# A change to a kernel

A Trainium2 kernel in raw Bass. Each change is traced through the code before it is run; then its result is given, and at the end why.

## The inputs

From the reference program:

~~~python
D_MODEL = 1024
BATCH = 1
SEQ = 1024
DEPTH = 1
N_ATTN_HEADS = 8
HEAD_DIM = 64
ATTN_WIDTH = N_ATTN_HEADS * HEAD_DIM
CONV_GROUPS = 8
CONV_WIDTH = 512
CONV_K = 3
D_FF = 4 * D_MODEL
PLE_DIM = 256
Q_BLOCK = 128
EPS = 1e-6
SPLIT_SIZES = (ATTN_WIDTH, ATTN_WIDTH, ATTN_WIDTH, CONV_WIDTH, CONV_WIDTH, CONV_WIDTH, D_MODEL, D_MODEL)
SPLIT_POINTS = tuple(int(v) for v in np.cumsum(SPLIT_SIZES)[:-1])
D_IN = sum(SPLIT_SIZES)
DEPTH_2 = 2
N_MEM = 256
BLOCK_Q = 128
MIX_WIDTH = D_MODEL
MEM_WIDTH = D_MODEL // 4
MAIN_WIDTH = MIX_WIDTH - MEM_WIDTH
MEM_HEADS = 4
MEM_DIM = MEM_WIDTH // MEM_HEADS
MLA_V = 64
MLA_HEADS = MAIN_WIDTH // MLA_V
MLA_NOPE = 64
MLA_ROPE = 32
MLA_QK = MLA_NOPE + MLA_ROPE
Q_LORA = 384
KV_LORA = 256
ROPE_THETA = 10000.0
MAX_POS_OFFSET = 4096
FOX_DIM = 64
FOX_HEADS = MAIN_WIDTH // FOX_DIM
N_A = (DEPTH_2 + 1) // 2
N_B = DEPTH_2 // 2
A_IN = Q_LORA + KV_LORA + MLA_ROPE + MEM_WIDTH + MIX_WIDTH
_drawn_inputs = setup_inputs
def setup_inputs(seed=0):
    out = dict(first_inputs(seed))
    for name, value in second_inputs(seed + 1).items():
        if name != "x":
            out[name + "_2"] = value
    return out
def setup_inputs(seed=0):
    import zlib
    import numpy as np
    out = dict(_drawn_inputs(seed))
    spreads = {}
    factors = {'g_ple': 8.0,
     'norm_pre_2': 5.145,
     'norm_post_2': 7.744,
     'mem_norm_2': 8.0,
     'q_norm_a_2': 8.0,
     'kv_norm_a_2': 8.0}
    for name, (base, spread) in spreads.items():
        noise = np.random.default_rng([zlib.crc32(name.encode()), seed]).standard_normal(out[name].shape)
        drawn = base * np.exp(spread * noise) if base else spread * noise
        out[name] = __import__('jax').numpy.asarray(drawn.astype(out[name].dtype))
    for name, factor in factors.items():
        out[name] = (out[name] * factor).astype(out[name].dtype)
    return out
~~~

## The kernel

This version passes the check below. Parts that the changes do not touch are left out, as marked.

~~~python
from contextlib import ExitStack
import numpy as np
import concourse.bass as bass
from concourse import mybir
F32 = mybir.dt.float32
F32R = mybir.dt.float32r
I32 = mybir.dt.int32
ALU = mybir.AluOpType
ACT = mybir.ActivationFunctionType
AX = mybir.AxisListType
P = 128
S = 1024
D = 1024
KT = D // P
HALF = 512
N_MEM = 256
EPS = 1e-6
SB_PAIRS = 4
# ... lines 19 to 22 left out
FOX_PAIRS = 6
MAIN_TILES = 6
# ... lines 25 to 29 left out
C_ID, C_ONE, C_TRI, C_REST = 0, 128, 256, 384
C_MASK01, C_CAP, C_NEG = 512, 768, 1024
# ... lines 32 to 34 left out
N_CONST = 1554
# ... lines 36 to 47 left out
class Tally:
    def __init__(self):
        self.counts = {}
    def now(self, what):
        return self.counts.get(what if isinstance(what, str) else id(what), 0)
    def take(self, what, k=1):
        before = self.now(what)
        self.counts[what if isinstance(what, str) else id(what)] = before + k
# ... lines 56 to 62 stand in the diff
    def sem(name):
        return ctx.enter_context(nc.semaphore(name))
    con = sb("con", [P, N_CONST], F32)
    vec = sb("vec", [P, N_VEC], F32)
    tri_r = sb("tri_r", [P, P], F32R)
    rest_r = sb("rest_r", [P, P], F32R)
    id_r = sb("id_r", [P, P], F32R)
    neg_r = sb("neg_r", [P, 2, 256], F32R)
    zero_r = sb("zero_r", [P, P], F32R)
    neg_flat = neg_r[:, :, :].rearrange("p a b -> p (a b)")
# ... lines 73 to 81 left out
    hh = sb("hh", [P, KT, S], F32R)
    hl = sb("hl", [P, KT, S], F32R)
# ... lines 84 to 87 left out
    def at(unit, name, shape, dt, extra=0):
        with ExitStack() as s:
            if unit or extra:
                s.enter_context(nc.sbuf_tensor(name + "_below", [P, unit * UNIT // 4 + extra // 4], F32))
            t = s.enter_context(nc.sbuf_tensor(name, shape, dt))
        return t
    assert region + UNITS * UNIT <= nc.sbuf_usable_end, (region, nc.sbuf_usable_end)
    gate_t = z_t
    ident, ones = con[:, C_ID:C_ID + P], con[:, C_ONE:C_ONE + P]
    x_t = at(0, "x_t", [P, KT, S], F32)
    y_t = at(8, "y_t", [P, KT, S], F32)
# ... lines 99 to 114 stand in the diff
    cv = at(19, "cv", [P, S], F32)
    mix_t = at(16, "mix_t", [P, KT, S], F32)
# ... lines 117 to 126 left out
    km_h = [at(18 + 2 * i, f"km_h{i}", [P, 2, N_MEM], F32R) for i in range(2)]
    km_l = [at(18 + 2 * i, f"km_l{i}", [P, 2, N_MEM], F32R, 2048) for i in range(2)]
# ... lines 129 to 143 left out
    trig = at(18, "trig", [P, S], F32)
# ... lines 145 to 151 stand in the diff
    a_base, a_head, b_all = at(1, "a_base", [P, S], F32), at(2, "a_head", [P, S], F32R), at(3, "b_all", [P, S], F32R)
    fx, fe, fone = at(12, "fx", [P, S], F32), at(13, "fe", [P, S], F32), at(14, "fone", [P, S], F32)
    y_h, y_l = at(0, "y_h", [P, KT, S], F32R), at(8, "y_l", [P, KT, S], F32R)
    gt = [at(16 + i, f"gt{i}", [P, S], F32) for i in range(2)]
    go = [at(22 + i, f"go{i}", [P, S], F32) for i in range(4)]
    ps = ctx.enter_context(nc.psum_tensor("ps", [P, 2, S], F32))
    aux = ctx.enter_context(nc.psum_tensor("aux", [P, 2, HALF], F32))
    ob = ctx.enter_context(nc.psum_tensor("ob", [P, 2, HALF], F32))
    init_in, x_in, p_in, m_in, pos_in, xold_in = map(sem, ("init_in", "x_in", "p_in", "m_in", "pos_in", "xold_in"))
    raw_in, out_in = [sem(f"raw_in{i}") for i in range(2)], [sem(f"out_in{i}") for i in range(4)]
    ot_out, spill_done, end_out = map(sem, ("ot_out", "spill_done", "end_out"))
    w_high, w_split, slab_begun, work_done = map(sem, ("w_high", "w_split", "slab_begun", "work_done"))
    work_free = [sem(f"work_free{i}") for i in range(2)]
    act_end, dve_end, act_chain, dve_chain = map(sem, ("act_end", "dve_end", "act_chain", "dve_chain"))
    const_ready = sem("const_ready")
    high_ready, tile_ready, tile_split = map(sem, ("high_ready", "tile_ready", "tile_split"))
    sq_ready, sq_used, rt_ready, diag_ready = map(sem, ("sq_ready", "sq_used", "rt_ready", "diag_ready"))
    nt_ready, nh_ready, norm_ready = map(sem, ("nt_ready", "nh_ready", "norm_ready"))
    upd_ready, final_ready = map(sem, ("upd_ready", "final_ready"))
# ... lines 171 to 176 stand in the diff
    ahead_ready, fox_ready = map(sem, ("ahead_ready", "fox_ready"))
    gate_out, gate_in = [sem(f"gate_out{i}") for i in range(2)], sem("gate_in")
    block = ctx.enter_context(nc.Block())
    def barrier(eng, t, me):
        eng.drain().then_inc(me, 1)
        n = t.next("end")
# ... lines 183 to 193 stand in the diff
        for n in range(4 * heads + 1):
            h, c = divmod(n, 4)
# ... lines 196 to 199 left out
    MEMORY = ({(1, 0): "q"}, 2)
    LATENT = ({(0, 0): "q", (0, 1): "kv", (0, 2): "vt"}, 1)
    FOX = ({(0, 0): "q", (0, 1): "k", (1, 0): "v", (1, 1): "vt"}, 2)
# ... lines 203 to 205 left out
    def _(sp):
# ... lines 207 to 242 left out
    def _(pe):
        t = Tally()
        def work():
            w = t.take("work")
            if w >= 2:
                pe.wait_ge(work_free[w % 2], w // 2)
            return w, w % 2
        def evacuated(w):
            pe.wait_ge(work_free[w % 2], w // 2 + 1)
# ... lines 252 to 256 left out
        def proj(w, sl, ks, rh, rl, n=S, ready=None):
# ... lines 258 to 269 left out
        def product(ks, rh, rl, n=S, ready=None, sl=None):
            sl = slab() if sl is None else sl
            w, slot = work()
            proj(slot, sl, ks, rh, rl, n, ready)
            return w
        def transposes(src, n):
            w, slot = work()
            for j in range(n):
                m = pe.transpose(ps[:, slot, j * P:(j + 1) * P], src[:, j * P:(j + 1) * P], ident)
            m.then_inc(work_done, 1)
            return w
        def norm_stats(ktiles, n):
# ... lines 282 to 291 left out
            m.then_inc(work_done, 1)
# ... lines 293 to 295 left out
        pe.wait_ge(init_in, 32)
# ... lines 297 to 361 stand in the diff
        for m in range(KT):
# ... lines 363 to 369 stand in the diff
        def from_split(ktiles):
            base = t.take(tile_split, ktiles)
            return lambda i: pe.wait_ge(tile_split, base + i + 1)
        ready = from_split(KT)
# ... lines 374 to 377 left out
        ready = norm_tiles(KT)
# ... lines 379 to 394 left out
        ready = from_split(2)
# ... lines 396 to 404 left out
        ready = norm_tiles(KT)
        for layer in range(2):
# ... lines 407 to 414 left out
        ready = norm_tiles(KT)
        def attend(heads, pieces, project, q_of, k_of, v_of, rows, keys_of, causal, bias=None):
# ... lines 417 to 482 left out
                    project(piece, following)
# ... lines 484 to 490 stand in the diff
            for m in range(KT):
                product(range(KT), hh, hl)
# ... lines 493 to 498 left out
        for _ in range(5):
# ... lines 500 to 516 left out
        for piece in ("q", "kv", "vt"):
# ... lines 518 to 523 left out
        ready = norm_tiles(KT)
        memory_attention(1, ready)
        product(range(KT), hh, hl)
        def fox_piece(piece, pair):
# ... lines 528 to 530 left out
            else:
# ... lines 532 to 538 stand in the diff
        output()
        assert t.now("slab") == TOTAL_SLABS, (t.now("slab"), TOTAL_SLABS)
    vcol = lambda c, rows=slice(0, P): vec[rows, c:c + 1]
    ccol = lambda c, rows=slice(0, P): con[rows, c:c + 1]
    LO, HI = slice(0, 64), slice(64, P)
    @block.scalar
    def _(act):
        t = Tally()
        def work():
            w = t.take("work")
            act.wait_ge(work_done, w + 1)
            return w, w % 2
        def skip(n=1):
            t.take("work", n)
        def evacuated(w):
            act.wait_ge(work_free[w % 2], w // 2 + 1)
        def chain(ins):
            ins.then_inc(act_chain, 1)
            act.wait_ge(act_chain, t.next(act_chain))
        def copy(out_, in_, scale=1.0):
            return act.activation(out_, in_, ACT.Copy, scale=scale)
        def take_out(dst, func=ACT.Copy, n=S, **kw):
            w, slot = work()
            act.activation(dst, ps[:, slot, 0:n], func, **kw).then_inc(work_free[slot], 1)
            return w
        def norm_stats(src, ktiles, n, d, ready=None):
# ... lines 565 to 572 left out
            act.activation(rt[:, 0:n // P], ps[:, slot, 0:n // P], ACT.Sqrt, bias=ccol(C_EPS), scale=1.0 / d).then_inc(rt_ready, 1)
            skip()
        def norm_tiles(ktiles, n, dst):
            for k in range(ktiles):
                act.wait_ge(nt_ready, t.next(nt_ready))
                copy(dst[:, k, :], nt[k % 2][:, 0:n]).then_inc(nh_ready, 1)
# ... lines 579 to 585 stand in the diff
        act.wait_ge(init_in, 32)
        act.wait_ge(x_in, 16 * KT)
# ... lines 588 to 635 stand in the diff
            w = t.take("work")
            evacuated(w)
            copy(c_h[:, j, :], cv[:, :]).then_inc(high_ready, 1)
# ... lines 639 to 695 left out
        for layer in range(2):
# ... lines 697 to 706 left out
        def attend(heads, pieces, project, keys_of, tile_of):
            def turned():
                g = t.take("pt")
                act.wait_ge(pt_done, g + 1)
                copy(pt_h[g % 2][:, :], aux[:, g % 2, :]).then_inc(pth_ready, 1)
            for now, before, piece, following in attention_steps(heads, pieces):
                groups = keys_of(before % 4) // 256 if before is not None else 0
                for i in range(2):
                    if i < groups:
                        turned()
                    if now is not None:
                        keys = keys_of(now % 4)
                        w = t.take("work")
                        j = (2 * now + i) % 4
                        act.wait_ge(nm_ready, t.next(nm_ready))
                        act.activation(prob[now % 2][i][:, 0:keys], ps[:, w % 2, 0:keys], ACT.Exp, bias=nm[:, j:j + 1],
                                       scale=1.0, accum_out=rsum[:, j:j + 1]).then_inc(work_free[w % 2], 1)
                for _ in range(2, groups):
                    turned()
                if before is not None:
                    h, c = divmod(before, 4)
                    rows = (LO, HI)[h % 2]
                    o = t.take("oa")
                    act.wait_ge(oa_done, o + 1)
                    if c == 0 and h % 2 == 0:
                        if t.now(ot_out) > 0:
                            act.wait_ge(ot_out, t.now(ot_out))
                    copy(ot[rows, c * 256:(c + 1) * 256], ob[0:64, o % 2, 0:256]).then_inc(oa_taken, 1)
                    if c == 3 and h % 2 == 1:
                        act.wait_ge(oa_taken, t.now("oa"))
                        act.dma_start(spill_out[tile_of(h // 2)], ot[:, :]).then_inc(ot_out, 16)
                        t.take(ot_out, 16)
# ... lines 739 to 746 stand in the diff
                    act.wait_ge(gate_out[m % 2], 16 * (m // 2))
                w = take_out(gt[m % 2][:, :], ACT.Silu)
                evacuated(w)
                act.dma_start(spill_gate[m], gt[m % 2][:, :]).then_inc(gate_out[m % 2], 16)
# ... lines 751 to 822 left out
        for piece in ("q", "kv", "vt"):
# ... lines 824 to 826 left out
        ready = updated()
# ... lines 828 to 833 left out
        w, slot = work()
        act.preload_act_table_set("natural_log_exp_and_others")
        act.activation(fx[:, :], ps[:, slot, :], ACT.Identity, bias=vcol(V_BF)).then_inc(work_free[slot], 1)
        evacuated(w)
        chain(act.activation(fe[:, :], fx[:, :], ACT.Abs))
        chain(act.activation(fe[:, :], fe[:, :], ACT.Exp, scale=-1.0))
# ... lines 840 to 846 stand in the diff
            elif piece == "v":
                take_out(fvt[:, :])
            else:
                w, slot = work()
                copy(vf[pair % 2][0][:, :, :], ps[:, slot, :].rearrange("p (k f) -> p k f", k=8)).then_inc(high_ready, 1)
        act.wait_ge(fox_ready, 1)
        for piece in ("q", "k", "v", "vt"):
# ... lines 854 to 857 left out
    def _(dve):
        t = Tally()
        def work():
            w = t.take("work")
            dve.wait_ge(work_done, w + 1)
            return w, w % 2
        def skip(n=1):
            t.take("work", n)
        def evacuated(w):
            dve.wait_ge(work_free[w % 2], w // 2 + 1)
# ... lines 868 to 870 left out
        def chain(ins):
            dve.wait_ge(dve_chain, link(ins))
        def low(dst, src, hi):
            return dve.tensor_tensor(dst, src, hi.bitcast(F32), ALU.subtract)
        def low_out(dst, hi, slot_src, slot):
            dve.wait_ge(high_ready, t.next(high_ready))
            low(dst, slot_src, hi).then_inc(work_free[slot], 1)
# ... lines 878 to 909 left out
        def update(ysrc, xsrc, dst, gain, ready=upd_ready):
            w, slot = norm_stats(KT, S)
            before = None
            for k in range(KT + 1):
                if k < KT:
                    now = link(dve.scalar_tensor_tensor(out=ysrc[:, k, :], in0=ysrc[:, k, :], scalar=vcol(gain + k),
                                                        in1=ps[:, slot, :], op0=ALU.mult, op1=ALU.mult))
                if k > 0:
                    dve.wait_ge(dve_chain, before)
                    dve.tensor_tensor(dst[:, k - 1, :], xsrc[:, k - 1, :], ysrc[:, k - 1, :], ALU.add).then_inc(ready, 1)
                before = now
            dve.drain().then_inc(work_free[slot], 1)
        def zero_pads(pads):
            for q in pads:
# ... lines 924 to 930 stand in the diff
                i = dve.scalar_tensor_tensor(out=q_low[rows, h, :], in0=ps[rows, slot, :], scalar=SCALE_64,
                                             in1=q_high[rows, h, :].bitcast(F32), op0=ALU.mult, op1=ALU.subtract)
            i.then_inc(work_free[slot], 1)
        dve.wait_ge(init_in, 32)
        for dst, c in ((tri_r, C_TRI), (rest_r, C_REST), (id_r, C_ID)):
# ... lines 936 to 1001 stand in the diff
            w2, slot = work()
            evacuated(w)
            dve.tensor_tensor(cu[:, 2:2 + S], ps[:, slot, :], cc[:, :], ALU.mult).then_inc(work_free[slot], 1)
# ... lines 1005 to 1068 left out
        for layer in range(2):
# ... lines 1070 to 1079 left out
        def attend(heads, pieces, project, keys_of, forget=False):
# ... lines 1081 to 1101 left out
            for now, before, piece, following in attention_steps(heads, pieces):
# ... lines 1103 to 1114 left out
                    if i + 2 < groups:
                        turned()
# ... lines 1117 to 1124 stand in the diff
            if not gates_here:
                dve.wait_ge(gate_in, 16)
# ... lines 1127 to 1140 left out
        def rope(slot, dst):
            chain(dve.tensor_tensor(dst[64:96, :], ps[64:96, slot, :], trig[64:96, :], ALU.mult))
# ... lines 1143 to 1149 stand in the diff
        a0, a1, a2 = (a[HI, :] for a in ang)
        chain(dve.tensor_copy(a0, posi[HI, :]))
# ... lines 1152 to 1157 left out
        c1 = 6.28125
# ... lines 1159 to 1167 left out
        w, slot = work()
# ... lines 1169 to 1192 left out
        for piece in ("q", "kv", "vt"):
            latent_piece(piece, 0)
        attend(MLA_HEADS, LATENT, latent_piece, lambda c: (c + 1) * 256)
# ... lines 1196 to 1202 stand in the diff
        dve.wait_ge(ln_ready, t.next(ln_ready))
        chain(dve.scalar_tensor_tensor(out=fe[:, :], in0=fx[:, :], scalar=0.0, in1=fe[:, :], op0=ALU.min, op1=ALU.subtract))
        chain(dve.tensor_tensor_scan(out=fx[:, :], data0=fone[:, :], data1=fe[:, :], initial=0.0, op0=ALU.mult, op1=ALU.add))
        chain(dve.tensor_copy(b_all[:, :], fx[:, :]))
        chain(dve.tensor_copy(a_base[0:32, :], b_all[0:32, :].bitcast(F32)))
        chain(dve.tensor_tensor(a_base[32:64, :], fx[32:64, :], b_all[32:64, :].bitcast(F32), ALU.subtract))
# ... lines 1209 to 1220 stand in the diff
            elif piece == "v":
                skip()
# ... lines 1223 to 1226 left out
        for piece in ("q", "k", "v", "vt"):
# ... lines 1228 to 1236 left out
    for at, a, b in cols:
# ... lines 1238 to 1243 left out
    for pair in range(SB_PAIRS):
# ... lines 1245 to 1261 left out
    for layer in range(2):
# ... lines 1263 to 1274 left out
    for pair in range(FOX_PAIRS):
# ... lines 1276 to 1281 left out
    for at, g in gains:
# ... lines 1283 to 1291 left out
    before = i[:, None] < i[None, :]
# ... lines 1293 to 1311 left out
def kernel(**inputs):
# ... lines 1313 to 1315 left out
    arrays = {
# ... lines 1317 to 1327 left out
        "pos": np.ascontiguousarray(a["positions_2"][0]),
    }
# ... lines 1330 to 1335 stand in the diff
    program(nc, *args)
    r = run_bass_kernel_spmd(nc, [arrays], core_ids=[0])
    return np.ascontiguousarray(r.results[0]["out_t"].T)[None]
~~~

## The check

Each version is built for the chip and then run in the instruction-level simulator with its race detector on. The run must end, and the outputs must be finite and agree with the reference within bounds. A version can fail by a data race, a semaphore race, a deadlock, NaN or inf, wrong values, a read of memory that it has not written, or a refusal by the build. The simulator fills memory that was never written with NaN and refuses most reads of bytes that still belong to an earlier tile.

## Change 1, to the kernel above

~~~diff
--- before.py
+++ after.py
@@ -56,7 +56,7 @@
         return before
     def next(self, what, k=1):
         return self.take(what, k) + k
-def program(nc, wall, vecs, consts, xt, pt, memt, pos, spill_x, spill_out, spill_gate, out):
+def program(nc, wall, vecs, consts, xt, pt, memt, pos, spill_x, spill_o, spill_out, spill_gate, out):
     ctx = ExitStack()
     def sb(name, shape, dt):
         return ctx.enter_context(nc.sbuf_tensor(name, shape, dt))
@@ -99,16 +99,20 @@
     sq = [at(22 + i, f"sq{i}", [P, S], F32) for i in range(2)]
     nt = [at(24 + i, f"nt{i}", [P, S], F32) for i in range(2)]
     acc = at(26, "acc", [P, S], F32)
-    o_h, o_l = at(0, "o_h", [P, 4, S], F32R), at(4, "o_l", [P, 4, S], F32R)
-    qp_h, qp_l = at(8, "qp_h", [P, 2, S], F32R), at(10, "qp_l", [P, 2, S], F32R)
-    k_h, k_l = at(12, "k_h", [P, S], F32R), at(13, "k_l", [P, S], F32R)
-    vp_h, vp_l = at(14, "vp_h", [P, 2, 8, P], F32R), at(16, "vp_l", [P, 2, 8, P], F32R)
-    zb = [at(18 + i, f"zb{i}", [P, 2, HALF], F32) for i in range(2)]
-    eb = at(20, "eb", [P, 2, HALF], F32)
-    vt = at(20, "vt", [P, S], F32)
-    sp_h = [at(21 + i, f"sp_h{i}", [P, 2, HALF], F32R) for i in range(2)]
-    sp_l = [at(23 + i, f"sp_l{i}", [P, 2, HALF], F32R) for i in range(2)]
-    pw_h, pw_l = at(25, "pw_h", [P, 2, HALF], F32R), at(26, "pw_l", [P, 2, HALF], F32R)
+    pads = [(at(8 + 4 * i, f"qp_h{i}", [P, 2, S], F32R), at(10 + 4 * i, f"qp_l{i}", [P, 2, S], F32R)) for i in range(2)]
+    ks = [(at(2 + 2 * i, f"k_h{i}", [P, S], F32R), at(3 + 2 * i, f"k_l{i}", [P, S], F32R)) for i in range(2)]
+    vs = [(at(u, f"v_h{u}", [P, 8, P], F32R), at(u + 1, f"v_l{u}", [P, 8, P], F32R)) for u in (6, 16)]
+    vts = [at(u, f"vt{u}", [P, S], F32) for u in (6, 16)]
+    op = at(0, "op", [P, 2, S], F32R)
+    op_h, op_l = op[:, 0, :], op[:, 1, :]
+    zb = [at(18 + i, f"zb{i}", [P, 2, HALF], F32) for i in range(3)]
+    pw_l = [at(18 + i, f"pw_l{i}", [P, 2, HALF], F32R) for i in range(3)]
+    eb = [at(21 + i, f"eb{i}", [P, 2, HALF], F32) for i in range(3)]
+    sp_l = [at(21 + i, f"sp_l{i}", [P, 2, HALF], F32R) for i in range(3)]
+    sp_h = [at(24 + i, f"sp_h{i}", [P, 2, HALF], F32R) for i in range(2)]
+    pw_h = at(26, "pw_h", [P, 2, HALF], F32R)
+    o_all = at(0, "o_all", [P, 2, 4, S], F32R)
+    o_h, o_l = o_all[:, 0, :, :], o_all[:, 1, :, :]
     c_h, c_l = at(8, "c_h", [P, 4, S], F32R), at(12, "c_l", [P, 4, S], F32R)
     cc = at(16, "cc", [P, S], F32)
     cu = at(17, "cu", [P, 2 + S], F32)
@@ -145,7 +149,6 @@
     qf = at(19, "qf", [P, S], F32)
     ang = [at(22 + i, f"ang{i}", [P, S], F32) for i in range(3)]
     posi = at(25, "posi", [P, S], I32)
-    qf_pad = ((qp_h, qp_l), (at(12, "qp2_h", [P, 2, S], F32R), at(14, "qp2_l", [P, 2, S], F32R)))
     kf = [(at(4 + 2 * i, f"kf_h{i}", [P, S], F32R), at(5 + 2 * i, f"kf_l{i}", [P, S], F32R)) for i in range(2)]
     vf = [(at(18 + 2 * i, f"vf_h{i}", [P, 8, P], F32R), at(19 + 2 * i, f"vf_l{i}", [P, 8, P], F32R)) for i in range(2)]
     fvt = at(0, "fvt", [P, S], F32)
@@ -171,6 +174,8 @@
     ln_ready, sp_ready, sph_ready, spl_ready = map(sem, ("ln_ready", "sp_ready", "sph_ready", "spl_ready"))
     tri_done, d_ready, pwh_ready, pwl_ready = map(sem, ("tri_done", "d_ready", "pwh_ready", "pwl_ready"))
     av_done, oh_ready, o_ready = map(sem, ("av_done", "oh_ready", "o_ready"))
+    abs_ready, ea_ready, pw_ready, rest_done = map(sem, ("abs_ready", "ea_ready", "pw_ready", "rest_done"))
+    op_left, o_in = map(sem, ("op_left", "o_in"))
     nm_ready, p_ready, pn_ready, pt_done = map(sem, ("nm_ready", "p_ready", "pn_ready", "pt_done"))
     pth_ready, ptl_ready, oa_done, oa_taken = map(sem, ("pth_ready", "ptl_ready", "oa_done", "oa_taken"))
     table_ready, sin_ready, qn_ready, rope_ready = map(sem, ("table_ready", "sin_ready", "qn_ready", "rope_ready"))
@@ -183,11 +188,32 @@
         eng.wait_ge(act_end, n)
         eng.wait_ge(dve_end, n)
     SB_UNITS = []
-    for chunk in range(2):
-        for kb in range(4 * chunk + 3, -1, -1):
-            first = min(max(kb * P - chunk * HALF, 0), HALF - 256)
-            SB_UNITS.append((chunk, kb, first, HALF - first))
+    for pair in range(SB_PAIRS):
+        for chunk in range(2):
+            for kb in range(4 * chunk + 3, -1, -1):
+                first = min(max(kb * P - chunk * HALF, 0), HALF - 256)
+                SB_UNITS.append((pair, chunk, kb, first, HALF - first))
     NU = len(SB_UNITS)
+    SB_PIECES = {2: "q", 4: "k", 6: "v", 8: "vt"}
+    def sb_piece(step):
+        if 0 <= step < NU:
+            pair, u = divmod(step, NU // SB_PAIRS)
+            if u in SB_PIECES and pair + 1 < SB_PAIRS:
+                return SB_PIECES[u], pair + 1
+        return None, None
+    def sb_works(t):
+        w, z_work, piece_work = t.now("work"), {0: t.now("work")}, {}
+        for step in range(NU + 3):
+            if step + 1 < NU:
+                w += 1
+                z_work[step + 1] = w
+            if sb_piece(step)[0]:
+                w += 1
+                piece_work[step] = w
+        z_work["end"] = w + 1
+        return z_work, piece_work
+    def first_of_chunk(u):
+        return SB_UNITS[u][2] == 4 * SB_UNITS[u][1] + 3
     def attention_steps(heads, pieces):
         table, group = pieces
         steps = []
@@ -297,65 +323,75 @@
         norm_stats(KT, S)
         ready = norm_tiles(KT)
         pe.wait_ge(const_ready, 1)
-        for pair in range(SB_PAIRS):
-            for _ in range(2):
-                product(range(KT), hh, hl, ready=ready)
-                ready = None
-            w = product(range(KT), hh, hl)
-            evacuated(w)
-            w = transposes(vt, 8)
-            evacuated(w)
-            def z_unit(u):
-                chunk, kb, first, n = SB_UNITS[u]
-                w, slot = work()
-                for h in range(2):
-                    for j, (l, r) in enumerate(((k_h, qp_h), (k_l, qp_h), (k_h, qp_l))):
-                        q0 = chunk * HALF + first
-                        m = pe.matmul(ps[:, slot, h * HALF:h * HALF + n], l[:, kb * P:(kb + 1) * P],
-                                      r[:, h, q0:q0 + n], start=(j == 0), stop=(j == 2))
-                m.then_inc(work_done, 1)
-            def suffix(u, tri):
-                chunk, kb, first, n = SB_UNITS[u]
-                for h in range(2):
-                    for r in (sp_h[u % 2], sp_l[u % 2]):
-                        m = pe.matmul(aux[:, h, first:first + n], tri[:, :], r[:, h, 0:n],
-                                      start=False, stop=True, skip_group_check=True)
-                return m
-            def clear_sums():
-                for h in range(2):
-                    pe.matmul(aux[:, h, :], zero_r[:, :], neg_flat, start=True, stop=True, skip_group_check=True)
-            def av(u):
-                chunk, kb, first, n = SB_UNITS[u]
-                pe.wait_ge(pwl_ready, t.next(pwl_ready))
-                o = t.o_chunk % 2
-                if kb == 4 * chunk + 3:
-                    if t.o_chunk >= 2:
-                        pe.wait_ge(o_ready, t.o_chunk - 1)
-                    pe.matmul(ob[:, o, :], zero_r[:, :], neg_flat, start=True, stop=True, skip_group_check=True)
-                for h in range(2):
-                    for l, r in ((vp_h, pw_h), (vp_l, pw_h), (vp_h, pw_l)):
-                        m = pe.matmul(ob[:, o, first:first + n], l[:, h, kb, :], r[:, h, 0:n],
-                                      start=False, stop=True, skip_group_check=True)
-                m.then_inc(av_done, 1)
-                if kb == 0:
-                    t.o_chunk += 1
-            if pair == 0:
-                t.o_chunk = 0
-            z_unit(0)
-            for u in range(NU + 1):
-                if u + 1 < NU:
-                    z_unit(u + 1)
-                if u > 0:
-                    pe.wait_ge(d_ready, t.next(d_ready))
-                if u < NU:
-                    if SB_UNITS[u][1] == 4 * SB_UNITS[u][0] + 3:
-                        clear_sums()
-                    else:
-                        suffix(u - 1, rest_r)
-                    pe.wait_ge(spl_ready, t.next(spl_ready))
-                    suffix(u, tri_r).then_inc(tri_done, 1)
-                if u > 0:
-                    av(u - 1)
+        made = {}
+        def sb_project(piece, pair):
+            if piece == "vt":
+                evacuated(made["v", pair])
+                made[piece, pair] = transposes(vts[pair % 2], 8)
+            else:
+                made[piece, pair] = product(range(KT), hh, hl, ready=ready if (piece, pair) == ("q", 0) else None)
+        def logits(u):
+            pair, chunk, kb, first, n = SB_UNITS[u]
+            if u % (NU // SB_PAIRS) == 0:
+                evacuated(made["q", pair])
+                evacuated(made["k", pair])
+            w, slot = work()
+            k, q = ks[pair % 2], pads[pair % 2]
+            for h in range(2):
+                for j, (a, b) in enumerate(((0, 0), (1, 0), (0, 1))):
+                    q0 = chunk * HALF + first
+                    m = pe.matmul(ps[:, slot, h * HALF:h * HALF + n], k[a][:, kb * P:(kb + 1) * P],
+                                  q[b][:, h, q0:q0 + n], start=(j == 0), stop=(j == 2))
+            m.then_inc(work_done, 1)
+        def suffix(u, tri):
+            first, n = SB_UNITS[u][3:]
+            for h in range(2):
+                for r in (sp_h[u % 2], sp_l[u % 3]):
+                    m = pe.matmul(aux[:, h, first:first + n], tri[:, :], r[:, h, 0:n],
+                                  start=False, stop=True, skip_group_check=True)
+            return m
+        def clear(banks):
+            for h in range(2):
+                m = pe.matmul(banks[:, h, :], zero_r[:, :], neg_flat, start=True, stop=True, skip_group_check=True)
+            return m
+        def av(u):
+            pair, chunk, kb, first, n = SB_UNITS[u]
+            pe.wait_ge(pwl_ready, u + 1)
+            if first_of_chunk(u):
+                if t.now("chunks") > 0:
+                    pe.wait_ge(o_ready, t.now("chunks"))
+                t.take("chunks")
+                if chunk == 0:
+                    evacuated(made["vt", pair])
+                clear(ob)
+            v = vs[pair % 2]
+            for h in range(2):
+                for a, r in ((0, pw_h), (1, pw_h), (0, pw_l[u % 3])):
+                    m = pe.matmul(ob[0:64, h, first:first + n], v[a][:, kb, h * 64:(h + 1) * 64], r[:, h, 0:n],
+                                  start=False, stop=True, skip_group_check=True)
+            m.then_inc(av_done, 1)
+        for piece in ("q", "k", "v", "vt"):
+            sb_project(piece, 0)
+        logits(0)
+        clear(aux)
+        for step in range(NU + 3):
+            if step >= 3:
+                av(step - 3)
+            if step + 1 < NU:
+                logits(step + 1)
+            if 2 <= step < NU + 1:
+                u = step - 2
+                pe.wait_ge(d_ready, u + 1)
+                if first_of_chunk(u + 1):
+                    clear(aux).then_inc(rest_done, 1)
+                else:
+                    suffix(u, rest_r).then_inc(rest_done, 1)
+            if 1 <= step <= NU:
+                pe.wait_ge(spl_ready, step)
+                suffix(step - 1, tri_r).then_inc(tri_done, 1)
+            piece, pair = sb_piece(step)
+            if piece:
+                sb_project(piece, pair)
         for j in range(CONV_TILES):
             for _ in range(3):
                 product(range(KT), hh, hl)
@@ -363,7 +399,7 @@
             product(range(KT), hh, hl)
             product(range(KT), hh, hl)
             sl = slab()
-            product(range(4), o_h, o_l, sl=sl, ready=(lambda i: pe.wait_ge(o_ready, 2 * SB_PAIRS)) if m == 0 else None)
+            product(range(4), o_h, o_l, sl=sl, ready=(lambda i: pe.wait_ge(o_in, 32)) if m == 0 else None)
             product(range(4, 8), c_h, c_l, sl=sl,
                     ready=(lambda i: pe.wait_ge(tile_split, CONV_TILES)) if m == 0 else None)
         t.take(tile_split, CONV_TILES)
@@ -484,7 +520,7 @@
         def memory_attention(layer, ready):
             product(range(KT), hh, hl, ready=ready)
             attend(4, MEMORY, lambda piece, pair: product(range(KT), hh, hl),
-                   lambda h: [q[:, h % 2, :] for q in qf_pad[h // 2]], lambda h: (km_h[layer][:, h // 2, :], km_l[layer][:, h // 2, :]),
+                   lambda h: [q[:, h % 2, :] for q in pads[h // 2]], lambda h: (km_h[layer][:, h // 2, :], km_l[layer][:, h // 2, :]),
                    lambda h, kb: (vm_h[layer][:, kb, h * 64:h * 64 + 64], vm_l[layer][:, kb, h * 64:h * 64 + 64]),
                    P, lambda c: N_MEM, False)
         def gates():
@@ -532,7 +568,7 @@
                 state[piece] = product(range(KT), hh, hl)
         for piece in ("q", "k", "v", "vt"):
             fox_piece(piece, 0)
-        attend(2 * FOX_PAIRS, FOX, fox_piece, lambda h: [q[:, h % 2, :] for q in qf_pad[h // 2 % 2]], lambda h: kf[h // 2 % 2],
+        attend(2 * FOX_PAIRS, FOX, fox_piece, lambda h: [q[:, h % 2, :] for q in pads[h // 2 % 2]], lambda h: kf[h // 2 % 2],
                lambda h, kb: [v[:, kb, h % 2 * 64:h % 2 * 64 + 64] for v in vf[h // 2 % 2]],
                P, lambda c: (c + 1) * 256, True, (a_head, b_all))
         gates()
@@ -579,7 +615,7 @@
         def updated():
             base = t.take(upd_ready, KT)
             return lambda i: act.wait_ge(upd_ready, base + i + 1)
-        def q_pair(q=qp_h):
+        def q_pair(q):
             w, slot = work()
             copy(q[LO, 0, :], ps[LO, slot, :], SCALE_64)
             copy(q[HI, 1, :], ps[HI, slot, :], SCALE_64).then_inc(high_ready, 1)
@@ -588,48 +624,74 @@
         norm_stats(x_t, KT, S, D)
         norm_tiles(KT, S, hh)
         act.preload_act_table_set("natural_log_exp_and_others")
-        for pair in range(SB_PAIRS):
-            q_pair()
-            w, slot = work()
-            copy(k_h[:, :], ps[:, slot, :]).then_inc(high_ready, 1)
-            take_out(vt[:, :])
-            w, slot = work()
-            tiles = ps[:, slot, :].rearrange("p (k f) -> p k f", k=8)
-            copy(vp_h[:, 0, :, 0:64], tiles[:, :, 0:64])
-            copy(vp_h[:, 1, :, 64:P], tiles[:, :, 64:P]).then_inc(high_ready, 1)
-            d_base, spl_base, av_base = t.take(d_ready, NU), t.take(spl_ready, NU), t.take(av_done, NU)
-            for u in range(NU + 2):
-                if u < NU:
-                    n = SB_UNITS[u][3]
-                    w = t.take("work")
-                    evacuated(w)
-                    if spl_base + u > 0:
-                        act.wait_ge(spl_ready, spl_base + u)
-                    z, e = zb[u % 2][:, :, 0:n], eb[:, :, 0:n]
-                    chain(act.activation(e, z, ACT.Abs))
-                    chain(act.activation(e, e, ACT.Exp, scale=-1.0))
-                if 0 < u <= NU:
-                    nb = SB_UNITS[u - 1][3]
-                    zp = zb[(u - 1) % 2][:, :, 0:nb]
-                    act.wait_ge(d_ready, d_base + u)
-                    act.activation(zp, zp, ACT.Exp).then_inc(act_chain, 1)
-                    exp_done = t.next(act_chain)
-                if u < NU:
-                    act.activation(e, e, ACT.Ln, bias=ccol(C_ONE), scale=1.0).then_inc(ln_ready, 1)
-                if 0 < u <= NU:
-                    act.wait_ge(act_chain, exp_done)
-                    if av_base + u > 1:
-                        act.wait_ge(av_done, av_base + u - 1)
-                    copy(pw_h[:, :, 0:nb], zp).then_inc(pwh_ready, 1)
-                if u < NU:
-                    act.wait_ge(sp_ready, t.next(sp_ready))
-                    copy(sp_h[u % 2][:, :, 0:n], e).then_inc(sph_ready, 1)
-                if u >= 2 and SB_UNITS[u - 2][1] == 0:
-                    o = t.take("o_chunk")
-                    if av_base + u > 1:
-                        act.wait_ge(av_done, av_base + u - 1)
-                    c = SB_UNITS[u - 2][0]
-                    copy(o_h[:, pair, c * HALF:(c + 1) * HALF], ob[:, o % 2, :]).then_inc(oh_ready, 1)
+        def sb_take(piece, pair):
+            if piece == "q":
+                q_pair(pads[pair % 2][0])
+            elif piece == "k":
+                w, slot = work()
+                copy(ks[pair % 2][0][:, :], ps[:, slot, :]).then_inc(high_ready, 1)
+            elif piece == "v":
+                take_out(vts[pair % 2][:, :])
+            else:
+                w, slot = work()
+                copy(vs[pair % 2][0][:, :, :], ps[:, slot, :].rearrange("p (k f) -> p k f", k=8)).then_inc(high_ready, 1)
+        for piece in ("q", "k", "v", "vt"):
+            sb_take(piece, 0)
+        z_work, piece_work = sb_works(t)
+        for step in range(NU + 4):
+            a, m, b = step, step - 1, step - 2
+            if a < NU:
+                n = SB_UNITS[a][4]
+                w = z_work[a]
+                act.wait_ge(work_done, w + 1)
+                if a >= 3:
+                    act.wait_ge(rest_done, a - 2)
+                e = eb[a % 3][:, :, 0:n]
+                zsrc = ps[:, w % 2, :].rearrange("p (h q) -> p h q", h=2)
+                act.activation(e, zsrc[:, :, 0:n], ACT.Abs).then_inc(abs_ready, 1)
+            if 0 <= b < NU:
+                zb_n = zb[b % 3][:, :, 0:SB_UNITS[b][4]]
+                act.wait_ge(d_ready, b + 1)
+                act.activation(zb_n, zb_n, ACT.Exp).then_inc(pw_ready, 1)
+            if a < NU:
+                act.wait_ge(abs_ready, a + 1)
+                act.activation(e, e, ACT.Exp, scale=-1.0).then_inc(ea_ready, 1)
+            if 0 <= m < NU:
+                nm_ = SB_UNITS[m][4]
+                act.wait_ge(sp_ready, m + 1)
+                if m >= 2:
+                    act.wait_ge(rest_done, m - 1)
+                copy(sp_h[m % 2][:, :, 0:nm_], eb[m % 3][:, :, 0:nm_]).then_inc(sph_ready, 1)
+            if 0 <= b < NU:
+                act.wait_ge(pw_ready, b + 1)
+                if b >= 1:
+                    act.wait_ge(av_done, b)
+                copy(pw_h[:, :, 0:SB_UNITS[b][4]], zb_n).then_inc(pwh_ready, 1)
+            if a < NU:
+                act.wait_ge(ea_ready, a + 1)
+                act.activation(e, e, ACT.Ln, bias=ccol(C_ONE), scale=1.0).then_inc(ln_ready, 1)
+            done = step - 3
+            if 0 <= done < NU and SB_UNITS[done][2] == 0:
+                pair, chunk = SB_UNITS[done][0:2]
+                act.wait_ge(av_done, done + 1)
+                if chunk == 0 and pair > 0:
+                    act.wait_ge(op_left, 16 * pair)
+                cols = slice(chunk * HALF, (chunk + 1) * HALF)
+                copy(op_h[LO, cols], ob[0:64, 0, :])
+                copy(op_h[HI, cols], ob[0:64, 1, :]).then_inc(oh_ready, 1)
+            sent = step - 4
+            if 0 <= sent < NU and SB_UNITS[sent][1:3] == (1, 0):
+                pair = SB_UNITS[sent][0]
+                act.wait_ge(o_ready, 2 * pair + 2)
+                act.dma_start(spill_o[pair], op[:, :, :].bitcast(F32)).then_inc(op_left, 16)
+            piece, pair = sb_piece(step - 1)
+            if piece:
+                t.take("work", piece_work[step - 1] - t.now("work"))
+                sb_take(piece, pair)
+        t.take("work", z_work["end"] - t.now("work"))
+        act.wait_ge(op_left, 16 * SB_PAIRS)
+        for part in range(2):
+            act.dma_start(o_all[:, part, :, :].bitcast(F32), spill_o[:, :, part, :].rearrange("k p s -> p k s")).then_inc(o_in, 16)
         for j in range(CONV_TILES):
             take_out(cc[:, :])
             skip()
@@ -739,8 +801,8 @@
                 if piece:
                     project(piece, following)
         def memory_attention():
-            q_pair(qf_pad[0][0])
-            attend(4, MEMORY, lambda piece, pair: q_pair(qf_pad[pair][0]), lambda c: N_MEM, lambda pair: MAIN_TILES + pair)
+            q_pair(pads[0][0])
+            attend(4, MEMORY, lambda piece, pair: q_pair(pads[pair][0]), lambda c: N_MEM, lambda pair: MAIN_TILES + pair)
         def gates_to_dram():
             for m in range(KT):
                 if m >= 2:
@@ -840,7 +902,7 @@
         act.activation(fe[:, :], fe[:, :], ACT.Ln, bias=ccol(C_ONE), scale=1.0).then_inc(ln_ready, 1)
         def fox_piece(piece, pair):
             if piece == "q":
-                q_pair(qf_pad[pair % 2][0])
+                q_pair(pads[pair % 2][0])
             elif piece == "k":
                 w, slot = work()
                 copy(kf[pair % 2][0][:, :], ps[:, slot, :]).then_inc(high_ready, 1)
@@ -924,7 +986,7 @@
                 dve.memset(q[HI, 0, :].bitcast(F32), 0.0)
                 i = dve.memset(q[LO, 1, :].bitcast(F32), 0.0)
             return i
-        def q_pair(q_high=qp_h, q_low=qp_l):
+        def q_pair(q_high, q_low):
             w, slot = work()
             dve.wait_ge(high_ready, t.next(high_ready))
             for h, rows in ((0, LO), (1, HI)):
@@ -936,66 +998,77 @@
             dve.tensor_copy(dst[:, :], con[:, c:c + P])
         dve.tensor_copy(neg_flat, con[:, C_NEG:C_NEG + 512])
         dve.memset(zero_r[:, :].bitcast(F32), 0.0)
-        dve.memset(vp_h[:, 0, :, 64:P].bitcast(F32), 0.0)
-        dve.memset(vp_h[:, 1, :, 0:64].bitcast(F32), 0.0)
-        dve.memset(vp_l[:, 0, :, 64:P].bitcast(F32), 0.0)
-        dve.memset(vp_l[:, 1, :, 0:64].bitcast(F32), 0.0)
-        zero_pads((qp_h, qp_l)).then_inc(const_ready, 1)
+        zero_pads(pads[0] + pads[1]).then_inc(const_ready, 1)
         dve.wait_ge(x_in, 16 * KT)
         norm(x_t, KT, S, V_PRE, hh, hl)
-        for pair in range(SB_PAIRS):
-            q_pair()
-            w, slot = work()
-            low_out(k_l[:, :], k_h[:, :], ps[:, slot, :], slot)
-            skip()
-            w, slot = work()
-            dve.wait_ge(high_ready, t.next(high_ready))
-            tiles = ps[:, slot, :].rearrange("p (k f) -> p k f", k=8)
-            dve.tensor_tensor(vp_l[:, 0, :, 0:64], tiles[:, :, 0:64], vp_h[:, 0, :, 0:64].bitcast(F32), ALU.subtract)
-            low(vp_l[:, 1, :, 64:P], tiles[:, :, 64:P], vp_h[:, 1, :, 64:P]).then_inc(work_free[slot], 1)
-            pwl_base = t.take(pwl_ready, NU)
-            for u in range(NU + 2):
-                if 0 < u <= NU:
-                    chunk, kb, first, nb = SB_UNITS[u - 1]
-                    z = zb[(u - 1) % 2]
-                    dve.wait_ge(tri_done, t.next(tri_done))
-                    d = dve.tensor_tensor(z[:, :, 0:nb], z[:, :, 0:nb], aux[:, :, first:first + nb], ALU.subtract)
-                    if kb >= 4 * chunk:
-                        chain(d)
-                        a, b = (0, 256) if kb == 4 * chunk + 3 else (0, P)
-                        for h in range(2):
-                            d = dve.tensor_tensor(z[:, h, a:b], z[:, h, a:b], con[:, C_CAP + 256 - b:C_CAP + 256], ALU.min)
-                    d.then_inc(d_ready, 1)
-                if u < NU:
-                    chunk, kb, first, n = SB_UNITS[u]
-                    w, slot = work()
-                    z, e = zb[u % 2], eb
-                    if pwl_base + u > 1:
-                        dve.wait_ge(pwl_ready, pwl_base + u - 1)
-                    zsrc = ps[:, slot, :].rearrange("p (h q) -> p h q", h=2)
-                    dve.tensor_copy(z[:, :, 0:n], zsrc[:, :, 0:n]).then_inc(work_free[slot], 1)
-                    evacuated(w)
-                    dve.wait_ge(ln_ready, t.next(ln_ready))
-                    i = dve.scalar_tensor_tensor(out=e[:, :, 0:n], in0=z[:, :, 0:n], scalar=0.0, in1=e[:, :, 0:n],
-                                                 op0=ALU.max, op1=ALU.add)
-                    if kb >= 4 * chunk:
-                        chain(i)
-                        b = 256 if kb == 4 * chunk + 3 else P
-                        for h in range(2):
-                            i = dve.tensor_tensor(e[:, h, 0:b], e[:, h, 0:b], con[:, C_MASK01 + 256 - b:C_MASK01 + 256], ALU.mult)
-                    i.then_inc(sp_ready, 1)
-                if 0 < u <= NU:
-                    dve.wait_ge(pwh_ready, t.next(pwh_ready))
-                    low(pw_l[:, :, 0:nb], zb[(u - 1) % 2][:, :, 0:nb], pw_h[:, :, 0:nb]).then_inc(pwl_ready, 1)
-                if u < NU:
-                    dve.wait_ge(sph_ready, t.next(sph_ready))
-                    low(sp_l[u % 2][:, :, 0:n], e[:, :, 0:n], sp_h[u % 2][:, :, 0:n]).then_inc(spl_ready, 1)
-                if u >= 2 and SB_UNITS[u - 2][1] == 0:
-                    o = t.take("o_chunk")
-                    c = SB_UNITS[u - 2][0]
-                    dve.wait_ge(oh_ready, t.next(oh_ready))
-                    cols = slice(c * HALF, (c + 1) * HALF)
-                    low(o_l[:, pair, cols], ob[:, o % 2, :], o_h[:, pair, cols]).then_inc(o_ready, 1)
+        def sb_take(piece, pair):
+            if piece == "q":
+                q_pair(*pads[pair % 2])
+            elif piece == "k":
+                w, slot = work()
+                low_out(ks[pair % 2][1][:, :], ks[pair % 2][0][:, :], ps[:, slot, :], slot)
+            elif piece == "v":
+                skip()
+            else:
+                w, slot = work()
+                low_out(vs[pair % 2][1][:, :, :], vs[pair % 2][0][:, :, :],
+                        ps[:, slot, :].rearrange("p (k f) -> p k f", k=8), slot)
+        for piece in ("q", "k", "v", "vt"):
+            sb_take(piece, 0)
+        z_work, piece_work = sb_works(t)
+        for step in range(NU + 4):
+            a, m, b = step, step - 1, step - 2
+            if 0 <= b < NU:
+                pair, chunk, kb, first, n = SB_UNITS[b]
+                z = zb[b % 3]
+                dve.wait_ge(tri_done, b + 1)
+                d = dve.tensor_tensor(z[:, :, 0:n], z[:, :, 0:n], aux[:, :, first:first + n], ALU.subtract)
+                if kb >= 4 * chunk:
+                    chain(d)
+                    c0, c1 = (0, 256) if kb == 4 * chunk + 3 else (0, P)
+                    cap = con[:, C_CAP + 256 - c1:C_CAP + 256].unsqueeze(1).broadcast_to([P, 2, c1])
+                    d = dve.tensor_tensor(z[:, :, c0:c1], z[:, :, c0:c1], cap, ALU.min)
+                d.then_inc(d_ready, 1)
+            if 0 <= m < NU:
+                pair, chunk, kb, first, n = SB_UNITS[m]
+                z, e = zb[m % 3], eb[m % 3]
+                evacuated(z_work[m])
+                dve.wait_ge(ln_ready, m + 1)
+                i = dve.scalar_tensor_tensor(out=e[:, :, 0:n], in0=z[:, :, 0:n], scalar=0.0, in1=e[:, :, 0:n],
+                                             op0=ALU.max, op1=ALU.add)
+                if kb >= 4 * chunk:
+                    chain(i)
+                    c1 = 256 if kb == 4 * chunk + 3 else P
+                    mask = con[:, C_MASK01 + 256 - c1:C_MASK01 + 256].unsqueeze(1).broadcast_to([P, 2, c1])
+                    i = dve.tensor_tensor(e[:, :, 0:c1], e[:, :, 0:c1], mask, ALU.mult)
+                i.then_inc(sp_ready, 1)
+            if a < NU:
+                n, w = SB_UNITS[a][4], z_work[a]
+                dve.wait_ge(abs_ready, a + 1)
+                if a >= 3:
+                    dve.wait_ge(av_done, a - 2)
+                zsrc = ps[:, w % 2, :].rearrange("p (h q) -> p h q", h=2)
+                dve.tensor_copy(zb[a % 3][:, :, 0:n], zsrc[:, :, 0:n]).then_inc(work_free[w % 2], 1)
+            if 0 <= m < NU:
+                n = SB_UNITS[m][4]
+                dve.wait_ge(sph_ready, m + 1)
+                low(sp_l[m % 3][:, :, 0:n], eb[m % 3][:, :, 0:n], sp_h[m % 2][:, :, 0:n]).then_inc(spl_ready, 1)
+            if 0 <= b < NU:
+                n = SB_UNITS[b][4]
+                dve.wait_ge(pwh_ready, b + 1)
+                low(pw_l[b % 3][:, :, 0:n], zb[b % 3][:, :, 0:n], pw_h[:, :, 0:n]).then_inc(pwl_ready, 1)
+            done = step - 3
+            if 0 <= done < NU and SB_UNITS[done][2] == 0:
+                chunk = SB_UNITS[done][1]
+                dve.wait_ge(oh_ready, t.next(oh_ready))
+                cols = slice(chunk * HALF, (chunk + 1) * HALF)
+                low(op_l[LO, cols], ob[0:64, 0, :], op_h[LO, cols])
+                low(op_l[HI, cols], ob[0:64, 1, :], op_h[HI, cols]).then_inc(o_ready, 1)
+            piece, pair = sb_piece(step - 1)
+            if piece:
+                t.take("work", piece_work[step - 1] - t.now("work"))
+                sb_take(piece, pair)
+        t.take("work", z_work["end"] - t.now("work"))
         chain(dve.memset(cu[:, 0:2], 0.0))
         for j in range(CONV_TILES):
             w = t.take("work")
@@ -1117,8 +1190,8 @@
                 if piece:
                     project(piece, following)
         def memory_attention():
-            q_pair(*qf_pad[0])
-            attend(4, MEMORY, lambda piece, pair: q_pair(*qf_pad[pair]), lambda c: N_MEM)
+            q_pair(*pads[0])
+            attend(4, MEMORY, lambda piece, pair: q_pair(*pads[pair]), lambda c: N_MEM)
         def gates_and_output(gain, ready, gates_here):
             barrier(dve, t, dve_end)
             n_out = t.take("out_use", KT) // 4
@@ -1143,7 +1216,7 @@
             chain(dve.tensor_tensor(ps[64:96, slot, :], ps[96:P, slot, :], trig[96:P, :], ALU.mult))
             return dve.tensor_tensor(dst[64:96, :], ps[64:96, slot, :], dst[64:96, :], ALU.add)
         barrier(dve, t, dve_end)
-        zero_pads(qf_pad[0] + qf_pad[1])
+        zero_pads(pads[0] + pads[1])
         memory_attention()
         barrier(dve, t, dve_end)
         dve.wait_ge(pos_in, 16)
@@ -1196,7 +1269,7 @@
         gates_and_output(V_POST2, upd_ready, False)
         norm(x_t, KT, S, V_PRE2 + 8, hh, hl)
         barrier(dve, t, dve_end)
-        zero_pads(qf_pad[0] + qf_pad[1])
+        zero_pads(pads[0] + pads[1])
         memory_attention()
         w = t.take("work")
         chain(dve.memset(fone[:, :], 1.0))
@@ -1209,12 +1282,12 @@
         chain(dve.memset(a_base[HI, :], -1.0))
         chain(dve.tensor_tensor(b_all[96:P, :], fx[96:P, :], b_all[96:P, :].bitcast(F32), ALU.subtract))
         dve.memset(b_all[LO, :].bitcast(F32), 1.0)
-        chain(dve.memset(qf_pad[1][0][HI, 0, :].bitcast(F32), 0.0))
-        chain(dve.memset(qf_pad[1][0][LO, 1, :].bitcast(F32), 0.0))
-        dve.memset(qf_pad[1][1][HI, 0, :].bitcast(F32), 0.0).then_inc(fox_ready, 1)
+        chain(dve.memset(pads[1][0][HI, 0, :].bitcast(F32), 0.0))
+        chain(dve.memset(pads[1][0][LO, 1, :].bitcast(F32), 0.0))
+        dve.memset(pads[1][1][HI, 0, :].bitcast(F32), 0.0).then_inc(fox_ready, 1)
         def fox_piece(piece, pair):
             if piece == "q":
-                q_pair(*qf_pad[pair % 2])
+                q_pair(*pads[pair % 2])
             elif piece == "k":
                 w, slot = work()
                 low_out(kf[pair % 2][1][:, :], kf[pair % 2][0][:, :], ps[:, slot, :], slot)
@@ -1330,6 +1403,7 @@
     nc = bacc.Bacc("TRN2", target_bir_lowering=False, num_devices=1)
     args = [nc.dram_tensor(n, v.shape, mybir.dt.from_np(v.dtype), kind="ExternalInput").ap() for n, v in arrays.items()]
     args.append(nc.dram_tensor("spill_x", [P, KT, S], F32).ap())
+    args.append(nc.dram_tensor("spill_o", [SB_PAIRS, P, 2, S], F32).ap())
     args.append(nc.dram_tensor("spill_out", [KT, P, S], F32).ap())
     args.append(nc.dram_tensor("spill_gate", [KT, P, S], F32).ap())
     args.append(nc.dram_tensor("out_t", [D, S], F32, kind="ExternalOutput").ap())
~~~

### Trace

1. The hunks, in order.
- Signature and driver: adds the DRAM tensor `spill_o`.
- Buffers: units 0 to 26 are laid out again. `op` takes 0-1, `ks` 2-5, `vs`/`vts` 6-7 and 16-17, `pads` 8-15, `zb`/`pw_l` 18-20, `eb`/`sp_l` 21-23, `sp_h` 24-25, `pw_h` 26. `o_all` overlays 0-7.
- `qf_pad` is replaced by `pads`.
- Semaphores: `abs_ready`, `ea_ready`, `pw_ready`, `rest_done`, `op_left`, `o_in` are added.
- `SB_UNITS` now spans pairs; `sb_piece` and `sb_works` are new.
- PE: one pipeline over all units, on `ps`, `aux`, `ob`; the output product waits on `o_in`.
- ACT and DVE: the same pipeline, with waits by absolute counts in place of tallies.
- The later memory and FOX hunks only rename pads.

2. Counts. Each pair has 4 + 8 = 12 units, so `NU` = 48. PE issues `logits(step + 1)` and then, in the steps that have one, a piece. `sb_works` numbers z 0 as base, z 1 as base+1, and after step 2 the q piece takes base+4 (z 3 is base+3). All three engines take four works (q, k, v, vt) before the base, `skip()` included, so the work numbers agree. The end is base + 48 + 12.

3. Can the pipeline deadlock? At PE step s, `av(s-3)` needs `pwl_ready` s-2, from DVE step s-1. That step needs `tri_done` s-2 (PE step s-2), `abs_ready` s (ACT step s-1) and `av_done` s-3 (start of PE step s-1). With a piece at step s, the following `logits(s+2)` reuses the slot of `logits(s+1)`, freed in DVE step s+1. That copy needs `abs_ready` s+2, `tri_done` s and `av_done` s-1, and `av(s-2)` is issued ahead of that logits call. No cycle appears. At the last step, `rest_done` reaches 47 and its largest wait is 46.

4. Is a rotating buffer overwritten early? `zb[a % 3]` at a = 3 waits `av_done` 1, which covers `pw_l[0]`. `eb[0]` at a = 3 waits `rest_done` 1, after PE's last read of `sp_l[0]`. `sp_h[0]` at m = 2 waits `rest_done` 1. `pw_h` at b waits `av_done` b. `aux` is read after `tri_done` and next written after `d_ready`. These are covered.

5. PSUM. In one z slot, DVE's copy waits for `abs_ready`, so ACT and DVE do not meet in a bank. `clear(ob)` waits for `o_ready` of every previous chunk. The 64-row `av` writes follow a 128-row clear with start set; the Trainium skill's PSUM page says that write sets the bits of its quadrants and columns, so the later writes add to zero.

6. Operands. `low(op_l[HI, cols], ob[0:64, 1, :], op_h[HI, cols])` mixes start partitions, but only one input lies in SBUF. The skill's VectorE page restricts pairs of SBUF inputs, so this raises no objection. `broadcast_to` on `con` slices yields `[P, 2, c1]`, which matches the other operand.

7. Overlays. `ks[0]` lies in `x_t`. The first q product waits on the split tiles, so normalization has read `x_t` by then. `vts` and `v_h` share bytes, but ACT writes `v_h` after the transposes' `work_done`. For pair p+1, the pieces reuse buffers of pair p-1, whose PE reads precede in PE order. `cu` at unit 17 overlays the last `v_l`; DVE's final `oh_ready` wait follows ACT's `av_done` 48.

8. The spill. Pair p's DMA waits `o_ready` 2p+2; the next chunk-0 copy waits `op_left` 16(p+1), and DVE follows through `oh_ready`. ACT waits `op_left` 64 before it reloads `o_all`, and PE waits for the full 32 on `o_in`. That satisfies the skill's DMA page, which asks for full completion counts.

9. Do absolute counts leave any tally wrong for a later reader? The removed DVE loop had `dve.wait_ge(ln_ready, t.next(ln_ready))`, advancing DVE's tally by 48 over the four pairs. The new loop has `dve.wait_ge(ln_ready, m + 1)`, which leaves the tally untouched, while ACT still raises `ln_ready` 48 times. No `t.take(ln_ready, NU)` follows; after the loop only `t.take("work", ...)` is brought up to date.

10. `ln_ready` has a later user. In the forget-gate part ACT runs `fx` = Identity of `ps`, then Abs into `fe`, Exp in place, and Ln in place `.then_inc(ln_ready, 1)`. DVE, after `chain(dve.memset(fone[:, :], 1.0))`, runs `dve.wait_ge(ln_ready, t.next(ln_ready))` and then `scalar_tensor_tensor(out=fe, in0=fx, in1=fe)`. Before the change this wait was for 49, the increment of that very Ln. Now the tally is 48 too low: the visible code gives a wait for 1, which has held since the first unit. Any unseen use in unchanged lines would leave the same deficit.

11. Does another wait order this read? Between the memory attention and the read stand `w = t.take("work")`, which is tally arithmetic only, and the chained memset of `fone`, which waits only on DVE itself. The unit memory attention ends before ACT's Identity, Abs, Exp and Ln. Nothing makes DVE wait for ACT here. DVE reads `fx` and `fe` and then overwrites both (`fe` by this instruction, `fx` by the scan) while ACT's four activations may be under way.

12. Other replaced tallies. `d_ready`, `spl_ready`, `av_done` and `pwl_ready` show no printed later user. `high_ready` and `oh_ready` still go through `t.next`.

13. Weighing. The slot pipeline, the spill and the overlays appear ordered. The stale `ln_ready` wait exists on every schedule: ACT's writes of `fx` and `fe` are unordered with DVE's reads and writes. The detector should report that as a data race on SBUF; wrong or unwritten values would be its consequence. The forecast is a race in the forget-gate section.

Verdict before the run: it fails with a data race (chance of passing: 4 in 100).

### Result

The version read memory that it had not written, or went out of bounds.

~~~text
RuntimeError: Attempt to read data for sbuf tensor fx (id: 239) accessed memory that's potentially conflicting with
  - qp_h1 (line 92, 
~~~

## Trying a fix

Steps 9 and 10 found it. The cut message names `fx` and `qp_h1`, which share unit 12: with the `ln_ready` wait at 1, DVE reads `fx` before ACT's Identity writes it. The repair must return the tally of `NU` to DVE, covering any later user.

~~~diff
--- before.py
+++ after.py
@@ -1070,4 +1070,5 @@
                 sb_take(piece, pair)
         t.take("work", z_work["end"] - t.now("work"))
+        t.take(ln_ready, NU)
         chain(dve.memset(cu[:, 0:2], 0.0))
         for j in range(CONV_TILES):
~~~

After the loop DVE's tally of `ln_ready` stands at 48, equal to ACT's increments, so the forget-gate wait becomes 49 and only the Ln behind Identity, Abs and Exp can release it. ACT waits for nothing from this DVE read, so no new deadlock is expected. The other absolute waits have no printed later user through a tally. The remaining risk is a second fault later in the FOX section, hidden by this stop. Chance of passing: 88 in 100.

The patched version passed the check.

The run confirms that DVE's tally was the fault; the patched version was not run on a chip. The patch cures it and takes back nothing of the change. "The repair must return the tally" is too strong: an absolute wait for 49 at the forget-gate line would also do. The absolute wait for 49 takes it that no left-out line uses `ln_ready`. "ACT waits for nothing from this DVE read" is false: `act.wait_ge(fox_ready, 1)` follows it, but after the Ln, so no cycle arises.

## Why change 1 failed

Where only a wait for at least a count orders a read, the count must be one that cannot be reached before the data is written. Before the change, 4 × 12 tallied waits in the unit loop made the later one ask for 49, and that protected these reads.

A chip could be harmed too: the Trainium skill's architecture page says engines run in parallel and synchronize only through semaphores, so DVE could use stale query data. This was not run on one.

The trace in hindsight. What went wrong is step 13: "The detector should report that as a data race on SBUF", with unwritten values ranked as a mere consequence. Step 11 took it that ACT's activations "may be under way" and did not ask whether the first of them had started. ACT's `w, slot = work()` waits for a product, while DVE's path holds only `chain(dve.memset(fone[:, :], 1.0))`.

No step compared `fx` at unit 12 with `qp_h1`, which the new `pads` puts at 8 + 4 = 12. Step 7 listed overlays but not this one. With the check's rule on bytes of an earlier tile, that overlap made a refused read the likelier first report. In the earlier kernel the same unit was shared with `qp2_h`, and the wait for 49 protected it. Of the deciding steps, 9 and 10 hold, and the patched version's pass bears them out.

To carry over. When a rewrite replaces `t.next(sem)` waits by absolute counts, recompute every later tally-based wait on that semaphore. If one falls short, check whether the buffer read there overlays an earlier tile and has been written yet, before naming the failure.
